# A change to a kernel

A Trainium2 kernel in Tile. Each change is traced through the code before it is run; then its result is given, and at the end why.

## The inputs

From the reference program:

~~~python
D_MODEL = 1024
BATCH = 1
SEQ = 256
DEPTH = 2
N_A_LAYERS = DEPTH // 2
N_B_LAYERS = DEPTH - N_A_LAYERS
CONV_WIDTH = 3
D_FF = 2816
N_HEADS = 8
QK_NOPE_DIM = 128
QK_ROPE_DIM = 64
V_HEAD_DIM = 128
Q_LORA_RANK = 512
KV_LORA_RANK = 256
ROPE_THETA = 10000.0
RMS_EPS = 1e-6
Q_BLOCK = 128
DEPTH_2 = 1
GRID_W = 64
CTX_LEN = 256
N_MIXERS = 3
EPS = 1e-6
D_FF_2 = 4 * D_MODEL
N_DIRS = 2
GLA_HEADS = 4
GLA_DK = D_MODEL // 2
GLA_DV = D_MODEL
GLA_HK = GLA_DK // GLA_HEADS
GLA_HV = GLA_DV // GLA_HEADS
GLA_IN = 2 * GLA_DK + 2 * GLA_DV
GLA_GATE_RANK = 16
GLA_TAU = 16.0
GLA_CHUNK = 64
MLSTM_HEADS = 4
MLSTM_INNER = 2 * D_MODEL
MLSTM_HD = MLSTM_INNER // MLSTM_HEADS
MLSTM_QKV_BLOCK = 4
MLSTM_N_BLOCKS = MLSTM_INNER // MLSTM_QKV_BLOCK
MLSTM_CONV = 4
MLSTM_CHUNK = 64
POOL_WINDOWS = (2, 4, 8, 16)
POOL_GROUP = D_MODEL // len(POOL_WINDOWS)
_drawn_inputs = setup_inputs
def setup_inputs(seed=0):
    out = dict(first_inputs(seed))
    for name, value in second_inputs(seed + 1).items():
        if name != "x":
            out[name + "_2"] = value
    return out
def setup_inputs(seed=0):
    import zlib
    import numpy as np
    out = dict(_drawn_inputs(seed))
    spreads = {}
    factors = {'b_mix_norm': 8.0,
     'b_q_norm': 8.0,
     'kv_in_norm': 8.0,
     'kv_norm': 8.0,
     'ffn_norm': 3.268,
     'final_norm': 2.715,
     'ada_b_2': 3.254,
     'norm1_g_2': 6.989,
     'norm2_g_2': 19.681,
     'gla_b_a_2': 6.241,
     'gla_g_head_2': 8.0,
     'final_g_2': 7.732}
    for name, (base, spread) in spreads.items():
        noise = np.random.default_rng([zlib.crc32(name.encode()), seed]).standard_normal(out[name].shape)
        drawn = base * np.exp(spread * noise) if base else spread * noise
        out[name] = jnp.asarray(drawn.astype(out[name].dtype))
    for name, factor in factors.items():
        out[name] = (out[name] * factor).astype(out[name].dtype)
    return out
~~~

## The kernel

This version passes the check below.

~~~python
from contextlib import ExitStack
import concourse.bass as bass
from concourse import mybir
from concourse._compat import with_exitstack
F32 = mybir.dt.float32
F32R = mybir.dt.float32r
I32 = mybir.dt.int32
AF = mybir.ActivationFunctionType
ALU = mybir.AluOpType
AX = mybir.AxisListType
P = 128
T = 256
D = 1024
KD = D // P
FF = 2816
KF = FF // P
HEADS = 8
GH = 4
GC = 64
NC_ = T // GC
EPS = 1e-6
UP_PREFIX = 1
DOWN_PARTS = ((0, 8), (8, 15), (15, 22))
SLOTS = 35
AHEAD = 8
YIELD = 300
RAW = 6
VEC = {}
_n = 0
for _name, _w in (
    ("c", 8), ("c_ctx", 8), ("a_mix_norm", 8), ("a_conv", 24), ("b_mix_norm", 8), ("b_q_norm", 4), ("kv_in_norm", 8),
    ("kv_norm", 2), ("ffn_norm", 16), ("ffn_conv", 264), ("final_norm", 8), ("norm1_g", 8),
    ("norm2_g", 8), ("ada_b", 48), ("gla_b_a", 8), ("gla_g_head", 8), ("final_g", 8),
):
    VEC[_name] = _n
    _n += _w
NVEC = _n
CON = {}
_n = 0
for _name, _w in (("ident", 128), ("zero", 128), ("causal", 128), ("fold", 128), ("cs", 256), ("m0", 128), ("m1", 128)):
    CON[_name] = _n
    _n += _w
NCON = _n
@with_exitstack
def tile_kernel(ctx: ExitStack, tc, ins, out, stop=None):
    nc = tc.nc
    PSUM = bass.MemoryType.PSUM
    cp = ctx.enter_context(tc.tile_pool(name="cp", bufs=1))
    wp = ctx.enter_context(tc.tile_pool(name="wp", bufs=1))
    sp = ctx.enter_context(tc.tile_pool(name="sp", bufs=1))
    pp = ctx.enter_context(tc.tile_pool(name="pp", bufs=1, space=PSUM))
    dve, pe = nc.vector, nc.tensor
    tables = {AF.Sqrt: "sqrt_and_others", AF.Silu: "silu_and_others",
              AF.Exp: "natural_log_exp_and_others", AF.Ln: "natural_log_exp_and_others"}
    group = {"set": None, "now": [], "before": []}
    order_only = mybir.DependencyInfo(mybir.DependencyClass.NoSync, mybir.DependencyReason.DATA)
    def act(out, in_, func, **kw):
        table = tables.get(func)
        if table and table != group["set"]:
            group.update(set=table, now=[], before=group["now"])
            load = nc.scalar.preload_act_table_set(table).ins
            for i in group["before"]:
                tc.add_manual_dep(load, i.name, order_only, reason="table sets")
            group["before"].append(load)
        ins = nc.scalar.activation(out, in_, func, **kw).ins
        if table:
            for i in group["before"]:
                tc.add_manual_dep(ins, i.name, order_only, reason="table sets")
            group["now"].append(ins)
    def slot(name, dtype=F32):
        return sp.tile([P, 4 * T], dtype, tag="s", name=name, bufs=SLOTS)
    def quarters(t):
        return t.rearrange("p (a b) -> p a b", b=T)
    def work(name, n=T):
        return sp.tile([P, n], F32, tag="w", name=name, bufs=12, padded_shape=[P, T])
    def small(name, n=2):
        return sp.tile([P, n], F32, tag="t", name=name, bufs=12, padded_shape=[P, 16])
    def mm_ps(*shape):
        return pp.tile([P] + list(shape or (T,)), F32, tag="mm", name="mm", bufs=6)
    def ax_ps(*shape):
        return pp.tile([P] + list(shape or (T,)), F32, tag="ax", name="ax", bufs=2)
    order = []
    def use(*srcs):
        order.extend(srcs)
    def use_all(name, n):
        use(*[ins[name][u] for u in range(n)])
    def use_ffn(layer):
        use(*[ins["ffn_w_up"][layer, u] for u in range(2 * KF)])
        use(*[ins["ffn_w_down"][layer, m, :, a * P:b * P] for m in range(KD) for a, b in DOWN_PARTS])
    use_all("a_w_in", 24)
    use_all("a_w_out", 8)
    use_ffn(0)
    use_all("w_dkv", 3)
    use_all("b_w_dq", 4)
    use_all("w_ukv", 4)
    use_all("b_w_uq", 8)
    use_all("b_w_o", 8)
    use_ffn(1)
    use(ins["gla_a1"])
    use_all("gla_k", 4)
    stacked = len(order)
    use(ins["gla_a2"])
    use_all("gla_q", 4)
    use_all("gla_v", 8)
    use_all("gla_r", 8)
    use_all("gla_w_o", 8)
    use_all("mlp_w1", 32)
    use(*[ins["mlp_w2"][m, :, j * D:(j + 1) * D] for m in range(KD) for j in range(4)])
    raws, halves = {}, {}
    state = {"load": 0, "split": 0, "use": 0, "ahead": AHEAD}
    def load_to(n):
        while state["load"] < min(n, len(order)):
            i = state["load"]
            raws[i] = wp.tile([P, order[i].shape[-1]], F32, tag="raw", name="raw", bufs=RAW, padded_shape=[P, D])
            nc.sync.dma_start(raws[i], order[i])
            state["load"] += 1
    def split_to(n):
        while state["split"] < min(n, len(order)):
            i = state["split"]
            load_to(i + 1)
            t = raws.pop(i)
            n_ = t.shape[-1]
            hi = slot("hi", F32R)[:, :n_]
            lo = None if i == stacked else slot("lo", F32R)[:, :n_]
            with tc.high_priority(offset=-YIELD):
                act(hi, t, AF.Copy)
                if i == stacked:
                    q = slice(64, 96)
                    dve.tensor_tensor(hi[q], t[q], hi[q].bitcast(F32), op=ALU.subtract)
                else:
                    dve.tensor_tensor(lo, t, hi.bitcast(F32), op=ALU.subtract)
            halves[i] = (hi, lo)
            state["split"] += 1
            load_to(i + 1 + RAW)
    later = []
    def tick():
        due = [e for e in later if e[0] <= 0]
        later[:] = [[n - 1, f] for n, f in later if n > 0]
        for _, f in due:
            f()
    def defer(n, f):
        later.append([n, f])
    def flush():
        while later:
            later.sort(key=lambda e: e[0])
            later.pop(0)[1]()
    def unit():
        i = state["use"]
        state["use"] += 1
        split_to(min(i + state["ahead"], state["split"] + 2) if i < state["split"] else i + 1)
        return halves.pop(i)
    def mm3(ps, w, a, first, last):
        pe.matmul(ps, lhsT=w[0], rhs=a[:, 0], start=first, stop=False)
        pe.matmul(ps, lhsT=w[0], rhs=a[:, 1], start=False, stop=False)
        pe.matmul(ps, lhsT=w[1], rhs=a[:, 0], start=False, stop=last)
    def mm3_tok(ps, w, a, i, first, last):
        ah, al = a[:, 0, i * P:(i + 1) * P], a[:, 1, i * P:(i + 1) * P]
        pe.matmul(ps, lhsT=ah, rhs=w[0], start=first, stop=False)
        pe.matmul(ps, lhsT=al, rhs=w[0], start=False, stop=False)
        pe.matmul(ps, lhsT=ah, rhs=w[1], start=False, stop=last)
    def cols(w, k, n=P):
        return w[0][:, k * n:(k + 1) * n], w[1][:, k * n:(k + 1) * n]
    def project(A, w=None):
        w = w or unit()
        ps = mm_ps()
        for k in range(KD):
            if A[k] is None:
                flush()
            mm3(ps, cols(w, k), A[k], k == 0, k == KD - 1)
        tick()
        return ps
    class Pairs(list):
        def __init__(self, n):
            super().__init__([None] * n)
            self.tiles = {}
        def new(self, k):
            if k // 2 not in self.tiles:
                self.tiles[k // 2] = slot("a", F32R).rearrange("p (k q t) -> p k q t", k=2, q=2)
            self[k] = self.tiles[k // 2][:, k % 2]
            return self[k]
        def scaled(self, k, src, g):
            a = self.new(k)
            act(a[:, 0], src, AF.Copy, scale=g)
            dve.scalar_tensor_tensor(a[:, 1], src, g, a[:, 0].bitcast(F32), op0=ALU.mult, op1=ALU.subtract)
        def split(self, k, src):
            a = self.new(k)
            act(a[:, 0], src, AF.Copy)
            dve.tensor_tensor(a[:, 1], src, a[:, 0].bitcast(F32), op=ALU.subtract)
        def normed(self, k, src, g, r):
            t = work("n")
            dve.scalar_tensor_tensor(t, src, g, r, op0=ALU.mult, op1=ALU.mult)
            self.split(k, t)
        def modulated(self, k, src, g, r, shift):
            t = work("n")
            dve.scalar_tensor_tensor(t, src, g, r, op0=ALU.mult, op1=ALU.mult)
            a = self.new(k)
            act(a[:, 0], t, AF.Identity, bias=shift)
            dve.scalar_tensor_tensor(a[:, 1], t, shift, a[:, 0].bitcast(F32), op0=ALU.add, op1=ALU.subtract)
    vec = cp.tile([P, NVEC], F32, name="vec")
    nc.sync.dma_start(vec[:, :48], ins["vec"][:, :48])
    load_to(1)
    h = []
    for j in range(KD // 2):
        t = cp.tile([P, 2, T], F32, name=f"h{j}")
        nc.sync.dma_start(t, ins["x"][:, 2 * j:2 * j + 2])
        h += [t[:, 0], t[:, 1]]
    load_to(3)
    nc.sync.dma_start(vec[:, 48:], ins["vec"][:, 48:])
    load_to(RAW)
    con = cp.tile([P, NCON], F32, name="con")
    nc.sync.dma_start(con, ins["con"])
    ones = cp.tile([P, T], F32, name="ones")
    nc.gpsimd.memset(ones, 1.0)
    eps = cp.tile([P, 1], F32, name="eps")
    nc.gpsimd.memset(eps, EPS)
    def v(name, i):
        return vec[:, VEC[name] + i:VEC[name] + i + 1]
    def c(name, n=P):
        return con[:, CON[name]:CON[name] + n]
    ident = c("ident")
    class Stats:
        def __init__(self, n):
            self.n, self.acc = n, None
        def add(self, src):
            sq = work("sq")
            act(sq, src, AF.Square)
            if self.acc is None:
                self.acc = sq
            else:
                dve.tensor_tensor(self.acc, self.acc, sq, op=ALU.add)
        def rstd(self):
            ps = ax_ps()
            pe.matmul(ps, lhsT=ones[:, :P], rhs=self.acc, start=True, stop=True)
            sd = work("sd")
            act(sd, ps, AF.Sqrt, scale=1.0 / self.n, bias=eps)
            r = cp.tile([P, T], F32, name="rstd", tag="rstd", bufs=3)
            dve.reciprocal(r, sd)
            return r
    def conv(dst, ps, w0, w1, w2):
        act(dst, ps, AF.Copy, scale=w2)
        dve.scalar_tensor_tensor(dst[:, 1:], ps[:, :T - 1], w1, dst[:, 1:], op0=ALU.mult, op1=ALU.add)
        dve.scalar_tensor_tensor(dst[:, 2:], ps[:, :T - 2], w0, dst[:, 2:], op0=ALU.mult, op1=ALU.add)
    def out_proj(Zs, done, stages=()):
        begun = []
        def advance(e, to):
            m, w, ps, k0 = e
            for k in range(k0, to):
                if Zs[k] is None:
                    flush()
                mm3(ps, cols(w, k), Zs[k], k == 0, k == KD - 1)
            e[3] = max(k0, to)
        for m, (to, fn) in enumerate(stages):
            begun.append([m, unit(), mm_ps(), 0])
            for e in begun:
                advance(e, to)
            tick()
            fn()
        for m in range(KD):
            e = begun[m] if m < len(begun) else [m, unit(), mm_ps(), 0]
            advance(e, KD)
            if m >= len(begun):
                tick()
            defer(0, lambda m=m, ps=e[2]: done(m, ps))
            if m < len(begun):
                tick()
    def close(m, ps, g, st, A):
        dve.tensor_tensor(h[m], ps, h[m], op=ALU.add)
        if g is not None:
            A.scaled(m, h[m], v(*g(m)))
        st.add(h[m])
    def finish():
        flush()
        for k in range(KD):
            nc.sync.dma_start(out[:, k], h[k])
    ada_ps, ada_w, ada_n = {}, {}, [0, 0]
    mod = cp.tile([P, 48, 2], F32, name="mod")
    cz = cp.tile([P, KD, 32], F32, name="cz")
    def ada_load(n):
        while ada_n[0] < min(n, 24):
            u = ada_n[0]
            ada_w[u] = [slot("ada") for _ in range(2)]
            for half in range(2):
                nc.sync.dma_start(ada_w[u][half], ins["ada_w"][2 * u + half])
            ada_n[0] += 1
    def ada_step(ahead=2):
        n = ada_n[1]
        if n >= 24:
            return
        ada_n[1] += 1
        ada_load(n + 1 + ahead)
        g, k = n // 8, n % 8
        if k == 0:
            ada_ps[g] = ax_ps(512)
        ps = ada_ps[g]
        w = ada_w.pop(n)
        for j in range(4):
            pe.matmul(ps[32 * j:32 * j + 32], lhsT=cz[:, k], rhs=w[j // 2][:, (j % 2) * 512:(j % 2 + 1) * 512],
                      start=(k == 0), stop=(k == 7))
        if k == 7:
            rows = slot("rows")[:, :512]
            act(rows, ps, AF.Copy)
            def turn():
                pt = ax_ps(4, P)
                for s in range(4):
                    pe.transpose(pt[:, s], rows[:, s * P:(s + 1) * P], ident)
                b = vec[:, VEC["ada_b"] + 16 * g:VEC["ada_b"] + 16 * g + 16].rearrange("p (j s) -> p j s", s=4)
                src = pt.rearrange("p s (j q) -> p j s q", q=32)
                dst = mod[:, 16 * g:16 * g + 16].rearrange("p (j s) q -> p j s q", s=4)
                for q in range(2):
                    dve.tensor_tensor(dst[:, :, :, q], src[:, :, :, q], b, op=ALU.add)
            defer(1, turn)
    nc.gpsimd.memset(cz, 0.0)
    act(cz[:, :, 0], vec[:, VEC["c"]:VEC["c"] + KD], AF.Silu)
    act(cz[:, :, 1], vec[:, VEC["c_ctx"]:VEC["c_ctx"] + KD], AF.Silu)
    A, st = Pairs(KD), Stats(D)
    split_to(1)
    for k in range(KD):
        A.scaled(k, h[k], v("a_mix_norm", k))
    split_to(2)
    for k in range(KD):
        st.add(h[k])
    Z = Pairs(KD)
    for f in range(KD):
        pc = project(A)
        if f == 0:
            r = st.rstd()
            r2 = cp.tile([P, T], F32, name="r2")
            dve.tensor_tensor(r2, r, r, op=ALU.mult)
        ct = work("ct")
        dve.tensor_tensor(ct, pc, r2, op=ALU.mult)
        ph = project(A)
        pr = work("pr")
        dve.tensor_tensor(pr, ph, ct, op=ALU.mult)
        y = work("y")
        conv(y, pr, v("a_conv", f), v("a_conv", 8 + f), v("a_conv", 16 + f))
        dve.tensor_tensor(y, y, r, op=ALU.mult)
        if f == 0:
            ada_load(2)
        pb = project(A)
        def gate(f=f, pb=pb, y=y):
            dve.tensor_tensor(y, pb, y, op=ALU.mult)
            Z.split(f, y)
        defer(0, gate)
        if f > 0:
            ada_step()
    st, A = Stats(D), Pairs(KD)
    out_proj(Z, lambda m, ps: close(m, ps, lambda m: ("ffn_norm", m), st, A))
    if stop == "mixA":
        return finish()
    def ffn(layer, A, st, done, side=lambda n: None):
        B, Y = Pairs(KD), Pairs(KF)
        r = None
        for f in range(KF):
            gu = []
            for j in range(2):
                ps = project(A if f < UP_PREFIX else B)
                if r is None:
                    r = st.rstd()
                dst = work("gu")
                fi = layer * 132 + f + j * KF
                taps = [v("ffn_conv", fi + 44 * q) for q in range(3)]
                if f < UP_PREFIX:
                    un = work("un")
                    dve.tensor_tensor(un, ps, r, op=ALU.mult)
                    ps = un
                conv(dst, ps, *taps)
                gu.append(dst)
                if f < UP_PREFIX:
                    per = KD // (2 * UP_PREFIX)
                    for k in range((2 * f + j) * per, (2 * f + j + 1) * per):
                        B.normed(k, h[k], v("ffn_norm", 8 * layer + k), r)
            def act_mul(f=f, gu=gu):
                g, u = gu
                sg = work("sg")
                act(sg, g, AF.Silu)
                dve.tensor_tensor(u, sg, u, op=ALU.mult)
                Y.split(f, u)
            defer(1, act_mul)
            side(f)
        for m in range(KD):
            ps = mm_ps()
            for a, b in DOWN_PARTS:
                w = unit()
                for k in range(a, b):
                    if Y[k] is None:
                        flush()
                    mm3(ps, cols(w, k - a), Y[k], k == 0, k == KF - 1)
                tick()
            defer(0, lambda m=m, ps=ps: done(m, ps))
            side(KF + m)
    st2, A2 = Stats(D), Pairs(KD)
    ffn(0, A, st, lambda m, ps: close(m, ps, lambda m: ("kv_in_norm", m), st2, A2), lambda n: ada_step() if n < KF else None)
    if stop == "ffn0":
        return finish()
    CK, CQ, stk, stq = Pairs(2), Pairs(4), Stats(256), Stats(512)
    def latent(ps, g, st, out, k):
        t = work("lat")
        dve.tensor_tensor(t, ps, r, op=ALU.mult)
        out.scaled(k, t, g)
        st.add(t)
    cs = c("cs", T)
    ps = project(A2)
    r = st2.rstd()
    latent(ps, v("kv_norm", 0), stk, CK, 0)
    A3 = Pairs(KD)
    for k in range(KD):
        A3.scaled(k, h[k], v("b_mix_norm", k))
    latent(project(A2), v("kv_norm", 1), stk, CK, 1)
    ps = project(A2)
    tk = work("tk")
    dve.tensor_tensor(tk, cs, r, op=ALU.mult)
    dve.tensor_tensor(tk, ps, tk, op=ALU.mult)
    kr = cp.tile([P, T], F32, name="kr")
    latent(project(A3), v("b_q_norm", 0), stq, CQ, 0)
    ps = ax_ps()
    pe.matmul(ps, lhsT=c("fold"), rhs=tk, start=True, stop=True)
    act(kr, ps, AF.Copy)
    rk = stk.rstd()
    latent(project(A3), v("b_q_norm", 1), stq, CQ, 1)
    latent(project(A3), v("b_q_norm", 2), stq, CQ, 2)
    pcol = ax_ps(4)
    for i in range(2):
        pe.matmul(pcol[:, 2 * i:2 * i + 2], lhsT=rk[:, i * P:(i + 1) * P], rhs=ident[:, :2], start=True, stop=True)
    rcol = small("rcol", 4)
    act(rcol, pcol, AF.Copy)
    latent(project(A3), v("b_q_norm", 3), stq, CQ, 3)
    KN = [quarters(slot("kn")) for _ in range(2)]
    for n in range(2):
        w = unit()
        for j in range(4):
            ps = mm_ps()
            for k in range(2):
                mm3(ps, cols(w, 2 * j + k), CK[k], k == 0, k == 1)
            dve.tensor_tensor(KN[n][:, j], ps, rk, op=ALU.mult)
        if n == 0:
            rq = stq.rstd()
            csq = cp.tile([P, T], F32, name="csq")
            dve.tensor_tensor(csq, cs, rq, op=ALU.mult)
        tick()
    VV = [slot("vv") for _ in range(2)]
    for n in range(2):
        w = unit()
        for i in range(2):
            ps = mm_ps(512)
            for k in range(2):
                mm3_tok(ps, cols(w, k, 512), CK[k], i, k == 0, k == 1)
            act(VV[i][:, n * 512:(n + 1) * 512], ps, AF.Copy, scale=rcol[:, 2 * i:2 * i + 1])
        tick()
    SC = float((128 + 64) ** -0.5)
    ZO = Pairs(HEADS)
    QH, SM, PT = {}, {}, {}
    qpair = {}
    def queries(n):
        w = unit()
        pn, pr = mm_ps(), mm_ps()
        for k in range(4):
            mm3(pn, cols(w, k), CQ[k], k == 0, k == 3)
        for k in range(4):
            mm3(pr, cols(w, 4 + k), CQ[k], k == 0, k == 3)
        tick()
        if n % 2 == 0:
            qpair[n // 2] = quarters(slot("q"))
        q = qpair[n // 2][:, 2 * (n % 2):2 * (n % 2) + 2]
        dve.tensor_tensor(q[:, 0], pn, rq, op=ALU.mult)
        dve.tensor_tensor(q[:, 1], pr, csq, op=ALU.mult)
        QH[n] = q
    def scores(n):
        q = QH.pop(n)
        kn = KN[n // 4][:, n % 4]
        ps = ax_ps(2, T)
        if n % 2 == 0:
            SM[n] = quarters(slot("sm"))
            SM[n + 1] = SM[n]
        sm = SM[n][:, 2 * (n % 2):2 * (n % 2) + 2]
        SM[n] = sm
        for b in range(2):
            e = (b + 1) * P
            pe.matmul(ps[:, b, :e], lhsT=q[:, 0, b * P:e], rhs=kn[:, :e], start=True, stop=False)
            pe.matmul(ps[:, b, :e], lhsT=q[:, 1, b * P:e], rhs=kr[:, :e], start=False, stop=True)
        mx, tot = small("mx"), small("tot")
        mask = con[:, CON["zero"]:CON["zero"] + 2 * P]
        for b in range(2):
            e = (b + 1) * P
            dve.tensor_tensor_reduce(sm[:, b, :e], ps[:, b, :e], mask[:, 2 * P - e:], scale=1.0, scalar=-3e38,
                                     op0=ALU.add, op1=ALU.max, accum_out=mx[:, b:b + 1])
        dve.tensor_scalar(mx, mx, -SC, None, op0=ALU.mult)
        for b in range(2):
            e = (b + 1) * P
            act(sm[:, b, :e], sm[:, b, :e], AF.Exp, scale=SC, bias=mx[:, b:b + 1], accum_out=tot[:, b:b + 1])
        dve.reciprocal(tot, tot)
        for b in range(2):
            e = (b + 1) * P
            dve.tensor_scalar(sm[:, b, :e], sm[:, b, :e], tot[:, b:b + 1], None, op0=ALU.mult)
    def turned(n):
        sm = SM.pop(n)
        pt = ax_ps(3 * P)
        pe.transpose(pt[:, :P], sm[:, 0, :P], ident)
        pe.transpose(pt[:, P:2 * P], sm[:, 1, :P], ident)
        pe.transpose(pt[:, 2 * P:], sm[:, 1, P:], ident)
        PT[n] = slot("pt")[:, :3 * P]
        act(PT[n], pt, AF.Copy)
    def values(n):
        pt = PT.pop(n)
        po = ax_ps()
        o = n * P
        pe.matmul(po, lhsT=VV[0][:, o:o + P], rhs=pt[:, :T], start=True, stop=False)
        pe.matmul(po[:, P:], lhsT=VV[1][:, o:o + P], rhs=pt[:, T:], start=False, stop=True)
        ZO.split(n, po)
    for n in range(HEADS):
        queries(n)
        if n >= 3:
            values(n - 3)
        if n >= 2:
            turned(n - 2)
        if n >= 1:
            scores(n - 1)
    values(HEADS - 3)
    turned(HEADS - 2)
    scores(HEADS - 1)
    def late(n):
        values(HEADS - 2 + n)
        if n == 0:
            turned(HEADS - 1)
    st, A = Stats(D), Pairs(KD)
    out_proj(ZO, lambda m, ps: close(m, ps, lambda m: ("ffn_norm", 8 + m), st, A),
             ((5, lambda: late(0)), (6, lambda: late(1)), (7, lambda: None)))
    if stop == "mla":
        return finish()
    def md(i, m, which=0):
        return mod[:, 8 * i + m, which:which + 1]
    CX = []
    G1 = cp.tile([P, KD, 2], F32, name="g1")
    G2 = cp.tile([P, KD], F32, name="g2")
    for q in range(2):
        dve.scalar_tensor_tensor(G1[:, :, q], mod[:, 8:16, q], 1.0, vec[:, VEC["norm1_g"]:VEC["norm1_g"] + KD], op0=ALU.add, op1=ALU.mult)
    dve.scalar_tensor_tensor(G2, mod[:, 32:40, 0], 1.0, vec[:, VEC["norm2_g"]:VEC["norm2_g"] + KD], op0=ALU.add, op1=ALU.mult)
    stc, AC = Stats(D), Pairs(KD)
    rc = []
    def side(n):
        if n == KF - 1:
            for j in range(2):
                t = slot("cx")
                nc.sync.dma_start(quarters(t), ins["ctx"][:, 4 * j:4 * j + 4])
                CX.extend(quarters(t)[:, q] for q in range(4))
        if KF <= n < KF + 4:
            stc.add(CX[2 * (n - KF)])
            stc.add(CX[2 * (n - KF) + 1])
        if n == KF + 4:
            rc.append(stc.rstd())
        if n >= KF + 4:
            for k in range(2 * (n - KF - 4), 2 * (n - KF - 4) + 2):
                AC.modulated(k, CX[k], G1[:, k, 1:2], rc[0], md(0, k, 1))
    stf = Stats(D)
    ffn(1, A, st, lambda m, ps: close(m, ps, None, stf, None), side)
    if stop == "ffn1":
        return finish()
    TAU = 1.0 / 16.0
    st1, AL = Stats(D), Pairs(KD)
    reset = cp.tile([P, 4 * T], F32, name="reset")
    nc.gpsimd.memset(reset, 1.0)
    nc.gpsimd.memset(reset[:, ::GC], 0.0)
    def gates_in(A, w):
        pz = project(A, w)
        zz = slot("zz", F32R)[:, :T]
        act(zz, pz, AF.Copy)
        dve.tensor_tensor(zz[32:64], pz[32:64], zz[32:64].bitcast(F32), op=ALU.subtract)
        return zz
    def gates_out(zz, w):
        la = []
        for d in range(2):
            az, mz = quarters(slot("az")), quarters(slot("la"))
            for hp in range(2):
                ps = mm_ps(2, T)
                for j in range(2):
                    n = 4 * d + 2 * hp + j
                    pe.matmul(ps[:, j], lhsT=w[0][:, n * P:(n + 1) * P], rhs=zz, start=True, stop=True)
                    act(az[:, 2 * hp + j], ps[:, j], AF.Abs, bias=v("gla_b_a", n))
                    dve.tensor_scalar(mz[:, 2 * hp + j], ps[:, j], v("gla_b_a", n), 0.0, op0=ALU.add, op1=ALU.min)
            la.append((az, mz))
        return la
    def log_gates(la):
        for az, mz in la:
            act(az, az, AF.Exp, scale=-1.0)
            act(az, az, AF.Ln, bias=1.0)
            dve.tensor_tensor(mz, mz, az, op=ALU.subtract)
        return [mz for _, mz in la]
    def back(t, d):
        return t[:, ::-1] if d else t
    def second_norm():
        r = st1.rstd()
        for m in range(KD):
            AL.modulated(m, h[m], G1[:, m, 0:1], r, md(0, m))
    KC, KL, QL = (quarters(slot(n)) for n in ("kc", "kl", "ql"))
    wa = unit()
    zc = gates_in(AC, wa)
    r = stf.rstd()
    for m in range(KD):
        dve.scalar_tensor_tensor(h[m], h[m], v("final_norm", m), r, op0=ALU.mult, op1=ALU.mult)
        st1.add(h[m])
    wk = []
    for n in range(GH):
        wk.append(unit())
        act(KC[:, n], project(AC, wk[n]), AF.Copy)
        if n == 1:
            second_norm()
    wa2 = unit()
    lc = gates_out(zc, wa2)
    zl = gates_in(AL, wa)
    lc = log_gates(lc)
    for n in range(GH):
        act(KL[:, n], project(AL, wk[n]), AF.Copy)
    ll = log_gates(gates_out(zl, wa2))
    for n in range(GH):
        act(QL[:, n], project(AL), AF.Copy, scale=float(P ** -0.5))
    KX = []
    def context_decays():
        for d, la in enumerate(lc):
            e, g = quarters(slot("ec")), quarters(slot("eg"))
            for n in range(GH):
                dve.tensor_tensor_scan(back(e[:, n], 1 - d), ones, back(la[:, n], 1 - d), 0.0, op0=ALU.mult, op1=ALU.add)
            if d == 0:
                act(g[:, :, :T - 1], e[:, :, 1:], AF.Exp, scale=TAU)
                nc.gpsimd.memset(g[:, :, T - 1:], 1.0)
            else:
                act(g[:, :, 1:], e[:, :, :T - 1], AF.Exp, scale=TAU)
                nc.gpsimd.memset(g[:, :, :1], 1.0)
            dve.tensor_tensor(g, KC, g, op=ALU.mult)
            KX.append(g)
    VC, VL = ([slot(n) for _ in range(2)] for n in ("vc", "vl"))
    def value_half(n, between={}):
        ps = [mm_ps(512) for _ in range(4)]
        for kk in range(4):
            w = unit()
            for q, A in ((0, AC), (2, AL)):
                for i in range(2):
                    for k2 in range(2):
                        mm3_tok(ps[q + i], cols(w, k2, 512), A[2 * kk + k2], i, kk + k2 == 0, kk == 3 and k2 == 1)
            tick()
            if kk in between:
                between[kk]()
        for i in range(2):
            act(VC[i][:, n * 512:(n + 1) * 512], ps[i], AF.Copy)
            act(VL[i][:, n * 512:(n + 1) * 512], ps[2 + i], AF.Copy)
    KT, SX = [None] * GH, [quarters(slot("sx")) for _ in range(2)]
    def states(n):
        ps = ax_ps(2, T)
        for d in range(2):
            for i in range(2):
                pe.matmul(ps[:, d], lhsT=KT[n][:, d, i], rhs=VC[i][:, n * T:(n + 1) * T], start=(i == 0), stop=(i == 1))
        act(SX[n // 2][:, 2 * (n % 2):2 * (n % 2) + 2], ps, AF.Copy)
    def turn_keys(n):
        pt = ax_ps(4, P)
        for q in range(4):
            pe.transpose(pt[:, q], KX[q // 2][:, n, (q % 2) * P:(q % 2 + 1) * P], ident)
        if n % 2 == 0:
            KT[n] = slot("kt").rearrange("p (n d i s) -> p n d i s", n=2, d=2, i=2)
            KT[n + 1] = KT[n][:, 1]
            KT[n] = KT[n][:, 0]
        act(KT[n].rearrange("p d i s -> p (d i) s"), pt, AF.Copy)
    QD, KG, KE, Q2, Q1, K1 = ([None] * 2 for _ in range(6))
    def by_chunk(t):
        return t.rearrange("p (c u) -> p c u", u=GC)
    def decays(d):
        fl = "p a b -> p (a b)"
        b, x, qd, kg, ke, q2, cross = (slot(nm) for nm in ("b", "x", "qd", "kg", "ke", "q2", "cross"))
        dve.tensor_tensor_scan(back(b, d), reset, back(ll[d].rearrange(fl), d), 0.0, op0=ALU.mult, op1=ALU.add)
        last = by_chunk(b)[:, :, 0:1] if d else by_chunk(b)[:, :, GC - 1:]
        dve.tensor_tensor(by_chunk(x), last.to_broadcast([P, 16, GC]), by_chunk(b), op=ALU.subtract)
        el, cum = small("el", 16), small("cum", 16)
        act(el.unsqueeze(2), last, AF.Exp, scale=TAU)
        act(qd, b, AF.Exp, scale=TAU)
        act(kg, b, AF.Exp, scale=-TAU)
        act(ke, x, AF.Exp, scale=TAU)
        dve.tensor_tensor(qd, QL.rearrange(fl), qd, op=ALU.mult)
        dve.tensor_tensor(kg, KL.rearrange(fl), kg, op=ALU.mult)
        dve.tensor_tensor(ke, KL.rearrange(fl), ke, op=ALU.mult)
        C, E = cum.rearrange("p (n c) -> p n c", c=4), el.rearrange("p (n c) -> p n c", c=4)
        s = (3, 2, 1, 0) if d else (0, 1, 2, 3)
        nc.gpsimd.memset(C[:, :, s[0]], 1.0)
        dve.tensor_copy(C[:, :, s[1]], E[:, :, s[0]])
        dve.tensor_tensor(C[:, :, s[2]], C[:, :, s[1]], E[:, :, s[1]], op=ALU.mult)
        dve.tensor_tensor(C[:, :, s[3]], C[:, :, s[2]], E[:, :, s[2]], op=ALU.mult)
        dve.tensor_tensor(by_chunk(q2), by_chunk(qd), cum.unsqueeze(2).to_broadcast([P, 16, GC]), op=ALU.mult)
        q1, k1 = (cross[:, o:o + 512].rearrange("p (n t) -> p n t", n=GH) for o in (0, 512))
        near, far = (1, 0) if d else (0, 1)
        Qc, Kc = (t.rearrange("p (n c u) -> p n c u", n=GH, u=GC) for t in (qd, ke))
        def put(dst, at, src, scale):
            o = dst[:, :, at * GC:(at + 1) * GC]
            if scale is None:
                act(o, src, AF.Copy)
            else:
                dve.tensor_tensor(o, src, scale.unsqueeze(2).to_broadcast([P, GH, GC]), op=ALU.mult)
        put(q1, near, Qc[:, :, s[2]], None)
        put(q1, far, Qc[:, :, s[3]], E[:, :, s[2]])
        put(k1, near, Kc[:, :, s[0]], E[:, :, s[1]])
        put(k1, far, Kc[:, :, s[1]], None)
        QD[d], KG[d], KE[d], Q2[d] = (quarters(t) for t in (qd, kg, ke, q2))
        Q1[d], K1[d] = q1, k1
    def heads(t):
        return t.rearrange("p (n t) -> p n t", n=GH)
    AT = [None] * 2
    XT = slot("xt")
    def within(d, i):
        ps, pc = ax_ps(GH, P), ax_ps(GH, GC)
        at = heads(slot("at")[:, :512])
        nc.gpsimd.memset(at, 0.0)
        s0, t0 = (1, 0) if d else (0, 1)
        tt = slice(i * P, (i + 1) * P)
        for n in range(GH):
            pe.matmul(ps[:, n], lhsT=KG[d][:, n, tt], rhs=QD[d][:, n, tt], start=True, stop=True)
        ks, qs = (2 * i + s0) * GC, (2 * i + t0) * GC
        rows = slice(s0 * GC, (s0 + 1) * GC)
        for n in range(GH):
            pe.matmul(pc[rows, n], lhsT=KE[d][:, n, ks:ks + GC], rhs=QD[d][:, n, qs:qs + GC], start=True, stop=True)
        dve.copy_predicated(at, c("m1" if d else "m0").bitcast(I32).unsqueeze(1).to_broadcast([P, GH, P]), ps)
        dve.tensor_copy(at[rows, :, t0 * GC:(t0 + 1) * GC], pc[rows])
        if d:
            dve.tensor_tensor(AT[i], AT[i], at, op=ALU.add)
        else:
            AT[i] = at
    def across(d):
        ps = ax_ps(GH, P)
        for n in range(GH):
            pe.matmul(ps[:, n], lhsT=K1[d][:, n], rhs=Q1[d][:, n], start=True, stop=True)
        act(heads(XT[:, 512 * d:512 * d + 512]), ps, AF.Copy)
    value_half(0, {0: lambda: decays(0), 1: lambda: decays(1), 2: context_decays})
    value_half(1, {q: lambda q=q: turn_keys(q) for q in range(4)})
    ON = [quarters(slot("on")) for _ in range(2)]
    SS = {}
    def outputs(n, i):
        ps = ax_ps()
        tt = slice(i * P, (i + 1) * P)
        vv = slice(n * T, (n + 1) * T)
        sx = SX[n // 2][:, 2 * (n % 2):2 * (n % 2) + 2]
        pe.matmul(ps, lhsT=Q2[0][:, n, tt], rhs=sx[:, 0], start=True, stop=False)
        pe.matmul(ps, lhsT=Q2[1][:, n, tt], rhs=sx[:, 1], start=False, stop=False)
        pe.matmul(ps, lhsT=heads(XT[:, 512 * (1 - i):512 * (2 - i)])[:, n], rhs=VL[1 - i][:, vv], start=False, stop=False)
        pe.matmul(ps, lhsT=AT[i][:, n], rhs=VL[i][:, vv], start=False, stop=True)
        on = ON[n // 2][:, 2 * (n % 2) + i]
        j = 2 * (n % 2) + i
        if j == 0:
            SS[n // 2] = small("ss", 4)
        ss = SS[n // 2]
        act(on, ps, AF.Square, accum_out=ss[:, j:j + 1])
        act(on, ps, AF.Copy)
        if j == 3:
            act(ss, ss, AF.Sqrt, scale=1.0 / T, bias=eps)
            dve.reciprocal(ss, ss)
            for q in range(4):
                act(ON[n // 2][:, q], ON[n // 2][:, q], AF.Copy, scale=ss[:, q:q + 1])
    ZG = Pairs(KD)
    SG = [quarters(slot("sg")) for _ in range(2)]
    def gated(n):
        pt = ax_ps(2, T)
        for half in range(2):
            for i in range(2):
                pe.transpose(pt[:, half, i * P:(i + 1) * P], ON[n // 2][:, 2 * (n % 2) + i, half * P:(half + 1) * P], ident)
        for half in range(2):
            f = 2 * n + half
            y = work("zg")
            dve.scalar_tensor_tensor(y, pt[:, half], v("gla_g_head", f), SG[f // 4][:, f % 4], op0=ALU.mult, op1=ALU.mult)
            ZG.split(f, y)
    def silu_r(f):
        act(SG[f // 4][:, f % 4], project(AL), AF.Silu)
    silu_r(0)
    within(0, 0)
    states(0)
    silu_r(1)
    within(0, 1)
    across(0)
    states(1)
    silu_r(2)
    within(1, 0)
    states(2)
    silu_r(3)
    within(1, 1)
    across(1)
    states(3)
    for n in range(GH):
        outputs(n, 0)
        outputs(n, 1)
    silu_r(4)
    gated(0)
    silu_r(5)
    gated(1)
    silu_r(6)
    silu_r(7)
    st2, A = Stats(D), Pairs(KD)
    def mixed(m, ps):
        dve.scalar_tensor_tensor(h[m], ps, md(2, m), h[m], op0=ALU.mult, op1=ALU.add)
        A.scaled(m, h[m], G2[:, m:m + 1])
        st2.add(h[m])
    out_proj(ZG, mixed, ((4, lambda: gated(2)), (4, lambda: gated(3)), (6, lambda: None)))
    if stop == "gla":
        return finish()
    M3 = cp.tile([P, KD, 2, 2], F32R, name="m3")
    for q in range(2):
        act(M3[:, :, 0, q], mod[:, 24:32, 0], AF.Copy)
        dve.tensor_tensor(M3[:, :, 1, q], mod[:, 24:32, 0], M3[:, :, 0, q].bitcast(F32), op=ALU.subtract)
    B, Y = Pairs(KD), Pairs(32)
    r = None
    for f in range(32):
        rl = work("rl")
        if f < 2 * UP_PREFIX:
            w = unit()
            ps = mm_ps(T + 2)
            for k in range(KD):
                mm3(ps[:, T:], cols(w, k), M3[:, k], k == 0, k == KD - 1)
            for k in range(KD):
                if A[k] is None:
                    flush()
                mm3(ps[:, :T], cols(w, k), A[k], k == 0, k == KD - 1)
            tick()
            if r is None:
                r = st2.rstd()
            shift = small("shift", 1)
            act(shift, ps[:, T:T + 1], AF.Copy)
            un = work("un")
            dve.tensor_tensor(un, ps[:, :T], r, op=ALU.mult)
            act(rl, un, AF.Relu, bias=shift)
            per = KD // (2 * UP_PREFIX)
            for k in range(f * per, (f + 1) * per):
                B.modulated(k, h[k], G2[:, k:k + 1], r, md(3, k))
        else:
            act(rl, project(B), AF.Relu)
        a = Y.new(f)
        y = work("y")
        act(a[:, 0], rl, AF.Square)
        dve.tensor_tensor(y, rl, rl, op=ALU.mult)
        dve.tensor_tensor(a[:, 1], y, a[:, 0].bitcast(F32), op=ALU.subtract)
    stl = Stats(D)
    for m in range(KD):
        ps = mm_ps()
        for j in range(4):
            w = unit()
            for k in range(8):
                mm3(ps, cols(w, k), Y[8 * j + k], j + k == 0, j == 3 and k == 7)
            tick()
        def last(m=m, ps=ps):
            dve.scalar_tensor_tensor(h[m], ps, md(5, m), h[m], op0=ALU.mult, op1=ALU.add)
            stl.add(h[m])
        defer(0, last)
    if stop == "mlp":
        return finish()
    flush()
    r = stl.rstd()
    for m in range(KD):
        dve.scalar_tensor_tensor(h[m], h[m], v("final_g", m), r, op0=ALU.mult, op1=ALU.mult)
        (nc.sync if m % 2 else nc.scalar).dma_start(out[:, m], h[m])
def _layout(i):
    import numpy as np
    f = np.float32
    g = {k: np.asarray(v) for k, v in i.items()}
    def tiles(w):
        k, m = w.shape
        return w.reshape(k // P, P, m // P, P).transpose(2, 1, 0, 3).reshape(m // P, P, k)
    def feat(v):
        v = v.reshape(-1, v.shape[-1])
        return v.reshape(v.shape[0], -1, P).transpose(2, 0, 1).reshape(P, -1)
    def tok(x):
        return x.T.reshape(KD, P, T).transpose(1, 0, 2)
    o = {}
    o["x"] = tok(g["x"][0])
    o["ctx"] = tok(g["ctx_2"][0])
    o["vec"] = np.concatenate([feat(g[n]) for n in (
        "c_2", "c_ctx_2", "a_mix_norm", "a_conv", "b_mix_norm", "b_q_norm", "kv_in_norm", "kv_norm", "ffn_norm", "ffn_conv",
        "final_norm", "norm1_g_2", "norm2_g_2", "ada_b_2", "gla_b_a_2", "gla_g_head_2", "final_g_2")], axis=1)
    con = np.zeros((P, NCON), f)
    eye = np.eye(P, dtype=f)
    p, q = np.arange(P)[:, None], np.arange(P)[None, :]
    con[:, CON["ident"]:][:, :P] = eye
    con[:, CON["causal"]:][:, :P] = np.where(q <= p, f(0), f(-1e30))
    con[:, CON["fold"]:][:, :P] = (p % 64 == q % 64)
    inv = (f(1.0) / (f(10000.0) ** (np.arange(0, 64, 2, dtype=f) / f(64)))).astype(f)
    ang = (np.arange(T, dtype=f)[:, None] * inv[None, :]).astype(f)
    cos, sin = np.cos(ang).astype(f).T, np.sin(ang).astype(f).T
    con[:, CON["cs"]:][:, :T] = np.concatenate([cos, cos, -sin, sin])
    same = (p // GC) == (q // GC)
    con[:, CON["m0"]:][:, :P] = same & (p <= q)
    con[:, CON["m1"]:][:, :P] = same & (p >= q)
    o["con"] = con
    w = g["a_w_in"][0]
    b, c, hh = tiles(w[:, :D]), tiles(w[:, D:2 * D]), tiles(w[:, 2 * D:])
    o["a_w_in"] = np.stack([c, hh, b], axis=1).reshape(24, P, D)
    o["a_w_out"] = tiles(g["a_w_out"][0])
    o["ffn_w_up"] = np.stack([
        np.stack([tiles(w[:, :FF]), tiles(w[:, FF:])], axis=1).reshape(2 * KF, P, D) for w in g["ffn_w_up"]])
    o["ffn_w_down"] = np.stack([tiles(w) for w in g["ffn_w_down"]])
    def twice(w):
        a, b = w[..., :32], w[..., 32:]
        return np.concatenate([a, b, b, a], axis=-1)
    w = g["w_dkv"]
    o["w_dkv"] = tiles(np.concatenate([w[:, :256], twice(w[:, 256:])], axis=1))
    o["b_w_dq"] = tiles(g["b_w_dq"][0])
    w = g["b_w_uq"][0].reshape(512, HEADS, 192)
    o["b_w_uq"] = np.stack([
        np.concatenate([tiles(w[:, n, :P])[0], tiles(twice(w[:, n, P:]))[0]], axis=1) for n in range(HEADS)])
    w = g["w_ukv"].reshape(256, HEADS, 256)
    kn = tiles(np.ascontiguousarray(w[:, :, :P]).reshape(256, D))
    kn = kn.reshape(2, 4, P, 256).transpose(0, 2, 1, 3).reshape(2, P, D)
    vv = np.ascontiguousarray(w[:, :, P:]).reshape(2, P, 2, 512).transpose(2, 1, 0, 3).reshape(2, P, D)
    o["w_ukv"] = np.concatenate([kn, vv])
    o["b_w_o"] = tiles(g["b_w_o"][0])
    w = g["ada_w_2"][0]
    o["ada_w"] = w.reshape(8, P, 3, 2, 1024).transpose(2, 0, 3, 1, 4).reshape(48, P, D)
    w = g["gla_w_in_2"][0]
    o["gla_q"], o["gla_k"], o["gla_r"] = tiles(w[:, :512]), tiles(w[:, 512:1024]), tiles(w[:, 2048:])
    o["gla_v"] = w[:, 1024:2048].reshape(4, 2, P, 2, 512).transpose(3, 0, 2, 1, 4).reshape(8, P, D)
    a1 = np.zeros((D, P), f)
    a2 = np.zeros((P, 2, 512), f)
    for q in range(3):
        for d in range(2):
            at = slice(32 * q + 16 * d, 32 * q + 16 * d + 16)
            a1[:, at] = g["gla_w_a1_2"][0, d]
            a2[at, d] = g["gla_w_a2_2"][0, d]
    o["gla_a1"] = tiles(a1)[0]
    o["gla_a2"] = a2.reshape(P, D)
    o["gla_w_o"] = tiles(g["gla_w_o_2"][0])
    o["mlp_w1"] = tiles(g["mlp_w1_2"][0])
    o["mlp_w2"] = tiles(g["mlp_w2_2"][0])
    return {k: np.ascontiguousarray(a) for k, a in o.items()}
def _build(shapes, stop=None):
    import concourse.bacc as _bacc
    import concourse.tile as _tile
    nc = _bacc.Bacc("TRN2", target_bir_lowering=False, num_devices=1)
    ins = {n: nc.dram_tensor(f"in_{n}", s, F32, kind="ExternalInput").ap() for n, s in shapes.items()}
    out = nc.dram_tensor("out_0", (P, KD, T), F32, kind="ExternalOutput").ap()
    with _tile.TileContext(nc) as tc:
        tile_kernel(tc, ins, out, stop)
    return nc
def kernel(**inputs):
    import numpy as np
    from concourse.bass_utils import run_bass_kernel_spmd as _run
    arrays = _layout(inputs)
    nc = _build({n: a.shape for n, a in arrays.items()})
    r = _run(nc, [{f"in_{n}": a for n, a in arrays.items()}], core_ids=[0])
    got = r.results[0]["out_0"]
    return np.ascontiguousarray(got.transpose(2, 1, 0)).reshape(1, T, D)
~~~

## The check

Each version is built for the chip and then run in the instruction-level simulator with its race detector on. The run must end, and the outputs must be finite and agree with the reference within bounds. A version can fail by a data race, a semaphore race, a deadlock, NaN or inf, wrong values, a read of memory that it has not written, or a refusal by the build. The simulator fills memory that was never written with NaN and refuses most reads of bytes that still belong to an earlier tile. Tile gives a tile its slot at its first write; tiles of one tag take their slots in the order in which the code first writes them, while other ready work may be reordered; a deadlock over slots is found when the kernel is built. The race detector takes semaphore waits and drains, with what follows from them, as order. Queue order serves between TensorE's matmuls and transposes, except in the row-tile case below; on another engine it does not order a compute instruction's write after an earlier compute instruction's read, whatever the distance. It also counts as data races, when nothing orders them, two engines on one PSUM bank and 32-partition quadrant, reads included; two matmuls from different row tiles of one tiling mode into one bank and quadrant; and two Pool instructions in which different Q7 cores both read or both write the same 16 partitions, the cores being counted from each operand's start partition. A wait on an engine's compute instruction covers its earlier compute instructions. Most reads of SBUF or PSUM bytes last written under another tensor's name are refused, padding included.

## Change 1, to the kernel above

~~~diff
--- before.py
+++ after.py
@@ -23,6 +23,7 @@
 DOWN_PARTS = ((0, 8), (8, 15), (15, 22))
 SLOTS = 35
 AHEAD = 8
+AHEAD_GLA = 3
 YIELD = 300
 RAW = 6
 VEC = {}
@@ -98,10 +99,11 @@
     use_ffn(1)
     use(ins["gla_a1"])
     use_all("gla_k", 4)
+    use_all("gla_v", 4)
     stacked = len(order)
     use(ins["gla_a2"])
     use_all("gla_q", 4)
-    use_all("gla_v", 8)
+    use(*[ins["gla_v"][u] for u in range(4, 8)])
     use_all("gla_r", 8)
     use_all("gla_w_o", 8)
     use_all("mlp_w1", 32)
@@ -591,18 +593,32 @@
         for m in range(KD):
             AL.modulated(m, h[m], G1[:, m, 0:1], r, md(0, m))
     KC, KL, QL = (quarters(slot(n)) for n in ("kc", "kl", "ql"))
+    VC, VL = ([slot(n) for _ in range(2)] for n in ("vc", "vl"))
+    def values_part(A, w, ps, kk):
+        for i in range(2):
+            for k2 in range(2):
+                mm3_tok(ps[i], cols(w, k2, 512), A[2 * kk + k2], i, kk + k2 == 0, kk == 3 and k2 == 1)
+    def values_out(dst, ps, n):
+        for i in range(2):
+            act(dst[i][:, n * 512:(n + 1) * 512], ps[i], AF.Copy)
+    state["ahead"] = AHEAD_GLA
     wa = unit()
     zc = gates_in(AC, wa)
     r = stf.rstd()
     for m in range(KD):
         dve.scalar_tensor_tensor(h[m], h[m], v("final_norm", m), r, op0=ALU.mult, op1=ALU.mult)
         st1.add(h[m])
-    wk = []
+    wk, wv = [], []
     for n in range(GH):
         wk.append(unit())
         act(KC[:, n], project(AC, wk[n]), AF.Copy)
         if n == 1:
             second_norm()
+    ps = [mm_ps(512) for _ in range(2)]
+    for kk in range(4):
+        wv.append(unit())
+        values_part(AC, wv[kk], ps, kk)
+    values_out(VC, ps, 0)
     wa2 = unit()
     lc = gates_out(zc, wa2)
     zl = gates_in(AL, wa)
@@ -626,21 +642,6 @@
                 nc.gpsimd.memset(g[:, :, :1], 1.0)
             dve.tensor_tensor(g, KC, g, op=ALU.mult)
             KX.append(g)
-    VC, VL = ([slot(n) for _ in range(2)] for n in ("vc", "vl"))
-    def value_half(n, between={}):
-        ps = [mm_ps(512) for _ in range(4)]
-        for kk in range(4):
-            w = unit()
-            for q, A in ((0, AC), (2, AL)):
-                for i in range(2):
-                    for k2 in range(2):
-                        mm3_tok(ps[q + i], cols(w, k2, 512), A[2 * kk + k2], i, kk + k2 == 0, kk == 3 and k2 == 1)
-            tick()
-            if kk in between:
-                between[kk]()
-        for i in range(2):
-            act(VC[i][:, n * 512:(n + 1) * 512], ps[i], AF.Copy)
-            act(VL[i][:, n * 512:(n + 1) * 512], ps[2 + i], AF.Copy)
     KT, SX = [None] * GH, [quarters(slot("sx")) for _ in range(2)]
     def states(n):
         ps = ax_ps(2, T)
@@ -723,8 +724,21 @@
         for n in range(GH):
             pe.matmul(ps[:, n], lhsT=K1[d][:, n], rhs=Q1[d][:, n], start=True, stop=True)
         act(heads(XT[:, 512 * d:512 * d + 512]), ps, AF.Copy)
-    value_half(0, {0: lambda: decays(0), 1: lambda: decays(1), 2: context_decays})
-    value_half(1, {q: lambda q=q: turn_keys(q) for q in range(4)})
+    ps = [mm_ps(512) for _ in range(2)]
+    for kk in range(4):
+        values_part(AL, wv[kk], ps, kk)
+        if kk < 2:
+            decays(kk)
+    values_out(VL, ps, 0)
+    pc, pl = ([mm_ps(512) for _ in range(2)] for _ in range(2))
+    for kk in range(4):
+        w = unit()
+        values_part(AC, w, pc, kk)
+        values_part(AL, w, pl, kk)
+        if kk == 0:
+            context_decays()
+    values_out(VC, pc, 1)
+    values_out(VL, pl, 1)
     ON = [quarters(slot("on")) for _ in range(2)]
     SS = {}
     def outputs(n, i):
@@ -762,19 +776,24 @@
             ZG.split(f, y)
     def silu_r(f):
         act(SG[f // 4][:, f % 4], project(AL), AF.Silu)
+    state["ahead"] = AHEAD
     silu_r(0)
     within(0, 0)
-    states(0)
+    turn_keys(0)
     silu_r(1)
     within(0, 1)
     across(0)
-    states(1)
+    turn_keys(1)
+    states(0)
     silu_r(2)
     within(1, 0)
-    states(2)
+    turn_keys(2)
+    states(1)
     silu_r(3)
     within(1, 1)
     across(1)
+    turn_keys(3)
+    states(2)
     states(3)
     for n in range(GH):
         outputs(n, 0)
@@ -785,18 +804,19 @@
     gated(1)
     silu_r(6)
     silu_r(7)
-    st2, A = Stats(D), Pairs(KD)
+    st2, A = Stats(D), [None] * KD
     def mixed(m, ps):
         dve.scalar_tensor_tensor(h[m], ps, md(2, m), h[m], op0=ALU.mult, op1=ALU.add)
-        A.scaled(m, h[m], G2[:, m:m + 1])
+        a = slot("a3", F32R)[:, :2 * T + 4].rearrange("p (q t) -> p q t", q=2)
+        act(a[:, 0, T:], mod[:, 24 + m, 0:1].to_broadcast([P, 2]), AF.Copy)
+        dve.tensor_tensor(a[:, 1, T:], mod[:, 24 + m, 0:1].to_broadcast([P, 2]), a[:, 0, T:].bitcast(F32), op=ALU.subtract)
+        act(a[:, 0, :T], h[m], AF.Copy, scale=G2[:, m:m + 1])
+        dve.scalar_tensor_tensor(a[:, 1, :T], h[m], G2[:, m:m + 1], a[:, 0, :T].bitcast(F32), op0=ALU.mult, op1=ALU.subtract)
+        A[m] = a
         st2.add(h[m])
     out_proj(ZG, mixed, ((4, lambda: gated(2)), (4, lambda: gated(3)), (6, lambda: None)))
     if stop == "gla":
         return finish()
-    M3 = cp.tile([P, KD, 2, 2], F32R, name="m3")
-    for q in range(2):
-        act(M3[:, :, 0, q], mod[:, 24:32, 0], AF.Copy)
-        dve.tensor_tensor(M3[:, :, 1, q], mod[:, 24:32, 0], M3[:, :, 0, q].bitcast(F32), op=ALU.subtract)
     B, Y = Pairs(KD), Pairs(32)
     r = None
     for f in range(32):
@@ -805,11 +825,9 @@
             w = unit()
             ps = mm_ps(T + 2)
             for k in range(KD):
-                mm3(ps[:, T:], cols(w, k), M3[:, k], k == 0, k == KD - 1)
-            for k in range(KD):
                 if A[k] is None:
                     flush()
-                mm3(ps[:, :T], cols(w, k), A[k], k == 0, k == KD - 1)
+                mm3(ps, cols(w, k), A[k], k == 0, k == KD - 1)
             tick()
             if r is None:
                 r = st2.rstd()
~~~

### Trace

1. The hunks in order.
- `AHEAD_GLA = 3`: a new constant.
- Weight order: `gla_v` 0..3 moves ahead of `stacked`; 4..7 stays after `gla_q`.
- `VC`, `VL` (tag "s") are declared earlier; `values_part`, `values_out` are added; `state["ahead"]` drops to 3.
- `wv` keeps four weight pairs; two "mm" tiles accumulate the context values, columns 0..511.
- `value_half` is removed.
- Its two calls are replaced; `turn_keys` leaves this place.
- `ahead` returns to 8; `turn_keys` and `states` are interleaved with `silu_r`.
- `A` becomes a list of eight "a3" slots, [P,2,258]; `M3` is removed.
- The first two MLP groups become one 258-column accumulation.

2. Does the order of `unit()` calls match `order`? With a the index of `gla_a1`: `wa`=a, `wk`=a+1..a+4, `wv`=a+5..a+8, `wa2`=a+9, which is the new `stacked`. Then q = a+10..a+13, v4..7 = a+14..a+17, r, w_o. Each matches. `gla_v` is laid out as [column half, kk], so units 0..3 are n=0 and 4..7 are n=1, as `values_out(..., 0)` and `(..., 1)` use them.

3. Accumulation flags in `values_part`: start at `kk + k2 == 0`, stop at kk=3, k2=1, one 512-column bank per `ps[i]`. `A[2*kk+k2]` covers 0..7. `AC` is complete, since its last `side` calls precede it. The flags equal those of the removed loop. "mm" has 6 slots and at most four of these are open together.

4. `tick()` left with `value_half`. Is anything deferred there? The last `close` of ffn(1) runs at the tick inside `gates_in(AC, wa)`, before `stf.rstd()`. Nothing is queued afterwards until `out_proj`, so the removed ticks were empty.

5. Writers before readers: `KX` is filled at kk==0 of the second value loop, before `turn_keys(0)`. `states(n)` follows `turn_keys(n)` for n=0..3. `VC` columns n*256.. are written by both `values_out` calls earlier. Each "ax" tile is copied out inside the function that makes it; `within` needs both slots and gets them. Nothing is read early.

6. The "a3" tile: 516 floats of 1024. Plane 0 columns 256..257 hold hi(shift), plane 1 the remainder, columns 0..255 the scaled h. All 258 columns of both planes are written before `mm3`. `ps = mm_ps(T + 2)` is 1032 bytes, within a bank; N=258 is even. The DVE inputs both start at partition 0, and free-dim broadcasts are legal access patterns. `ps[:, T:T+1]` gives W·shift, unscaled by r, as before. The values hold.

7. Slots of tag "s", 35 in all: does a first write need a slot that only later work frees? First the lookahead. After steady running at ahead 8, `wa`'s predecessor left split = a+7, so units up to a+6 exist. With ahead 3, `unit()` for i splits to i+3, leaving i+1 and i+2 held after use.
At `values_out(VC, ps, 0)`: AC 4, AL 4, wa 2, wk 8, wv 8, wa2 1, q0 2, zc 1, KC 1, VC 2 = 33. The `cx` tiles and ffn's Y are released. This fits.

8. Next `wa2 = unit()` with i=a+9 splits to a+12, so q1 (a+11) adds hi and lo: 35. Then `gates_out(zc, wa2)` writes `az`, `la` for d=0, which needs 37 while `zc` and `wa2` are still to be read for d=1.
Which of the 35 can be released without these writes?
- wa: its last reader is `gates_in(AL, wa)`, traced later, which reads `AL` and `wa` and writes the PSUM tile `pz`. The matmuls release wa without an "s" slot, provided "mm" order permits.
- wk: released by `project(AL, wk[n])`, also PSUM-only on the matmul side.
- AC, wv, AL, KC, VC, q0, q1: readers far later.

9. Follow the "mm" tag, whose tiles are first written in code order: G0..G3 (the four `ps` of `gates_out`), pz, K0..K3. Six slots, all earlier tiles released. G0 and G1 are read by writes into `az0`/`la0`, which have no slot, so they stay held; G2, G3 likewise. The matmuls into G0..G3 need only `zc` and `wa2`; they run, and `zc` is then released: 34 held. pz takes the fifth slot and releases wa: 32 held. K0 takes the sixth and releases wk[0]: 30. So step 8's shortage is not final if TensorE work can run ahead, which reordering of ready work allows. The five free slots go to az0, la0, az1, la1 and zl: 35. G0..G3 drain, K1..K3 run and release six more: 29. `log_gates` releases both az: 27. KL takes one: 28. The second `gates_out` takes four and frees zl and wa2: 30, then 28 after the az tiles go. Even without K0, az0 and la0 fit and free G0, G1. No cycle closes here.

10. Held now: AC 4, AL 4, wv 8, q0 q1 4, KC, KL 2, VC 2, lc 2, ll 2 = 28. The QL loop: n=0 splits q2 (30), QL (31), q0 freed (29); n=1 splits q3, frees q1; n=2 splits v4; n=3 splits v5. After it: AC 4, AL 4, wv 8, v4 v5 4, KC KL QL 3, VC 2, lc 2, ll 2 = 29.

11. The decays. The `values_part(AL, wv[kk])` matmuls need no "s" slot and two "mm" banks, so all four can run and free 8: 21. In strict code order, wv0 is freed first (27), `decays(0)` writes six more before `cross`, with ll0 freed after the scan, so at most 34. It keeps qd, kg, ke, q2, cross. After both: 21 − 2 + 10 = 29; VL adds 2: 31.

12. Second value loop. kk=0 splits v6 (33), frees v4 (31). `context_decays`: ec, eg (33), lc0 and ec freed (31), again for d=1, then KC freed: lc 2 and KC out, KX 2 in, 30. kk=1..3 each split one pair and free one; AC goes at the end: 26, holding r0, r1.

13. With ahead 8, each `unit()` adds up to two pairs. Base without weights: AL 4, VC 2, VL 2, decays 10, KX 2 = 20; KL and QL died in the decays, so step 12's figures are two too high (24 at the end). silu_r(0): weights reach r3, 6 held after use, SG 1, at 1, kt 1: 29. silu_r(1): +2, at, XT, sx: 34 with a transient of +2 before r1 is freed. The split of r4, r5 comes first at 29+4=33, r1 frees to 31, then at, XT, sx give 34. `across(0)` frees cross0, and `within(0,1)` frees kg0, ke0 and, with q2 made, qd0: 30. silu_r(2): 34, then 32, at transient, kt 33, and kt0 freed by `states(1)`: 32. silu_r(3) asks 36 before r3 frees; r3's matmuls do not need the new splits, so it drops to 34. `at` 35, then freed with kg1, ke1, qd1, cross1, KX. This closes, again through TensorE running ahead.

14. The eight "a3" slots replace four. During `out_proj`: ZG 4, weights up to 16, A 8, ON/SG at most 3: 31. MLP: A dies after f=1. The `out_proj` count is within 35.

15. No wrong value, unwritten read or race was found. The riskiest place is step 8, where code order asks for 37 slots of 35; it closes because `pe.matmul(ps[:, j], ..., rhs=zz` and `project(A, w)` in `gates_in` release `zc` and `wa` using PSUM alone. A slot deadlock at build remains the leading alternative if that run-ahead is not scheduled. The forecast is a pass.

Verdict before the run: it passes the check (chance of passing: 62 in 100).

### Result

The version passed the check.

## Why change 1 passed

A near version deadlocked:

~~~text
DeadlockException: Deadlock detected!
Tile hi_7994 (needed by I-7996, InstActivation from kernel.py::65) is waiting for a slot of tag 's' of pool 'sp' (bufs=35); all of that tag's slots are held by a_7419, a_7517, a_7615, a_7713, a_7876, a_7885, a_7894, a_7903, hi_7488, hi_7525, hi_7559, hi_7586, hi_7623, hi_7657, hi_7684, hi_7730, hi_7805, hi_7837, hi_7910, hi_7942, hi_7976, kc_7723, lo_7489, lo_7526, lo_7560, lo_7587, lo_7624, lo_7658, lo_7685, lo_7731, lo_7806, lo_7911, lo_7943, lo_7977, zz_7765.
[cut]
~~~

From that version to this one:

~~~diff
--- before.py
+++ after.py
@@ -24,4 +24,5 @@
 SLOTS = 35
 AHEAD = 8
+AHEAD_GLA = 3
 YIELD = 300
 RAW = 6
@@ -601,4 +602,5 @@
         for i in range(2):
             act(dst[i][:, n * 512:(n + 1) * 512], ps[i], AF.Copy)
+    state["ahead"] = AHEAD_GLA
     wa = unit()
     zc = gates_in(AC, wa)
@@ -775,4 +777,5 @@
     def silu_r(f):
         act(SG[f // 4][:, f % 4], project(AL), AF.Silu)
+    state["ahead"] = AHEAD
     silu_r(0)
     within(0, 0)
~~~

The tightest place is tag "s" (`SLOTS = 35`) between `wa = unit()` and `gates_out(zc, wa2)`, where `wk` and the new `wv` stay live. Tiles of one tag are first written in code order (rule of the check), so `VC` queues behind every earlier split.

The near version kept `ahead` at 8. Its message lists 35 holders: 8 `a`, 13 `hi`, 12 `lo`, `kc_7723` and `zz_7765`. By the code these are AC 4, AL 4, `wa` 2, `wk` 8, `wv` 8, `wa2` 1 (`hi_7837`, no `lo`), three `gla_q` pairs 6, KC and `zc`. `hi_7994` is likely the fourth `gla_q` unit. `VC` would need 43 slots, so `values_out` never frees its two "mm" tiles. With the four of `gates_out` all six are likely taken, and `gates_in(AL, wa)` cannot release `wa`. The build gave no program.

`state["ahead"] = AHEAD_GLA` leaves one `gla_q` pair split at that point: 33 with `VC`. The two banks drain, and `wa2 = unit()` brings 35. `project(A, w)` in `gates_in(AL, wa)` takes the fifth "mm" tile and frees `wa` (33); `project(AL, wk[n])` at n=0 takes the sixth (31). `az` and `la` then fit. On the chip: not run.

The trace in hindsight. Steps 7 to 9 decided it: 33, then 35, then release through PSUM-only matmuls. Step 9's "they run, and `zc` is then released: 34 held" is false, as is step 15's "release `zc` and `wa` using PSUM alone". Both `ps[:, j]` share one bank, so the j=1 matmul likely follows the j=0 reads, which need `az` and `la`; the near message still holds `zz_7765`. The counts are 35, 33, 31 with four free, not 34, 32, 30 with five. Step 11's "21 − 2 + 10 = 29" is 27, as KL and QL die; step 13 corrected the total. Step 14's "weights up to 16" is 20: the three staged units of `out_proj` stay live beside seven pairs split ahead. No "a3" tile is written yet at that point, so the total stays under the 31 given. The run-ahead of step 9 was a guess, which the pass settles for this build.

To carry over. When a change keeps weight tiles live longer in a shared tag, recount its slots with the lookahead at each first write in code order. Where the count passes `bufs`, check that the work which frees a slot can get its PSUM tile and does not itself wait on a slotless write.
